# A change to a kernel

A Trainium2 kernel in Tile. Each change is traced through the code before it is run; then its result is given, and at the end why.

## The inputs

From the reference program:

~~~python
D_MODEL = 1024
BATCH = 1
SEQ = 256
DEPTH = 2
CTX_LEN = 256
GRID_W = 64
MIX_WIDTH = D_MODEL
ATTN_HEAD_DIM = 64
ATTN_HEADS = MIX_WIDTH // (2 * ATTN_HEAD_DIM)
ATTN_KV_HEADS = ATTN_HEADS // 4
ATTN_GROUP = ATTN_HEADS // ATTN_KV_HEADS
ATTN_WIDTH = ATTN_HEADS * ATTN_HEAD_DIM
KV_WIDTH = ATTN_KV_HEADS * ATTN_HEAD_DIM
WINDOW = 128
BLOCK = 128
ROPE_BASE = 10000.0
RET_HEADS = 4
RET_WIDTH = MIX_WIDTH - ATTN_WIDTH
RET_V_DIM = RET_WIDTH // RET_HEADS
RET_QK_DIM = RET_V_DIM // 2
RET_QK_WIDTH = RET_HEADS * RET_QK_DIM
CHUNK = 128
IN_WIDTH = ATTN_WIDTH + 2 * KV_WIDTH + 2 * RET_QK_WIDTH + 2 * RET_WIDTH
D_FF = 256 * ((8 * D_MODEL // 3 + 255) // 256)
FFN_RESIDUAL = 0.5
N_MOD = 9
RMS_EPS = 1e-6
GN_EPS = 1e-5
NEG_INF = -1e30
kernel_name = 'hybrid_swa_retention_macaron_dit'
_drawn_inputs = setup_inputs
def setup_inputs(seed: int = 0) -> dict:
    key = jax.random.key(seed)
    ks = jax.random.split(key, 18)
    nrm = jax.random.normal
    f32 = jnp.float32
    base_logit = jnp.log(2.0 ** (5.0 + jnp.arange(RET_HEADS, dtype=f32)) - 1.0)
    return {
        'x': nrm(ks[0], (BATCH, SEQ, D_MODEL), f32),
        'c': nrm(ks[1], (BATCH, D_MODEL), f32),
        'ctx': nrm(ks[2], (BATCH, CTX_LEN, D_MODEL), f32),
        'c_ctx': nrm(ks[3], (D_MODEL,), f32),
        'ada_w': nrm(ks[4], (DEPTH, D_MODEL, N_MOD * D_MODEL), f32) * (0.5 * D_MODEL ** -0.5),
        'ada_b': nrm(ks[5], (DEPTH, N_MOD * D_MODEL), f32) * 0.01,
        'norm_pre': 1.0 + 0.05 * nrm(ks[6], (DEPTH, 3, D_MODEL), f32),
        'norm_post': 1.0 + 0.05 * nrm(ks[7], (DEPTH, 3, D_MODEL), f32),
        'ffn1_wi': nrm(ks[8], (DEPTH, D_MODEL, 2 * D_FF), f32) * D_MODEL ** -0.5,
        'ffn1_wo': nrm(ks[9], (DEPTH, D_FF, D_MODEL), f32) * D_FF ** -0.5,
        'ffn2_wi': nrm(ks[10], (DEPTH, D_MODEL, 2 * D_FF), f32) * D_MODEL ** -0.5,
        'ffn2_wo': nrm(ks[11], (DEPTH, D_FF, D_MODEL), f32) * D_FF ** -0.5,
        'w_in': nrm(ks[12], (DEPTH, D_MODEL, IN_WIDTH), f32) * D_MODEL ** -0.5,
        'w_out': nrm(ks[13], (DEPTH, MIX_WIDTH, D_MODEL), f32) * MIX_WIDTH ** -0.5,
        'attn_sink': 0.5 * nrm(ks[14], (DEPTH, ATTN_HEADS), f32),
        'ret_decay_fwd': base_logit + 0.05 * nrm(ks[15], (DEPTH, RET_HEADS), f32),
        'ret_decay_bwd': base_logit + 0.05 * nrm(ks[16], (DEPTH, RET_HEADS), f32),
        'ret_gn': 1.0 + 0.05 * nrm(ks[17], (DEPTH, RET_WIDTH), f32),
    }
def setup_inputs(seed=0):
    import zlib
    import numpy as np
    out = dict(_drawn_inputs(seed))
    spreads = {}
    factors = {}
    for name, (base, spread) in spreads.items():
        noise = np.random.default_rng([zlib.crc32(name.encode()), seed]).standard_normal(out[name].shape)
        drawn = base * np.exp(spread * noise) if base else spread * noise
        out[name] = jnp.asarray(drawn.astype(out[name].dtype))
    for name, factor in factors.items():
        out[name] = (out[name] * factor).astype(out[name].dtype)
    return out
~~~

## The kernel

This version passes the check below.

~~~python
from contextlib import ExitStack
import concourse.bass as bass
import concourse.tile as tile
from concourse import mybir
from concourse._compat import with_exitstack
from concourse.masks import make_identity
F32 = mybir.dt.float32
R = mybir.dt.float32r
AF = mybir.ActivationFunctionType
ALU = mybir.AluOpType
AX = mybir.AxisListType
P = 128
L = 2
D = 1024
KT = 8
NFF = 22
TOK = 512
LAT = 256
NMOD = 9
RMS_EPS = 1e-6
GN_EPS = 1e-5
NEG = -1e30
@with_exitstack
def hybrid_kernel(ctx: ExitStack, tc: tile.TileContext, A: dict, out: bass.AP):
    nc = tc.nc
    pool = lambda name, bufs, **kw: ctx.enter_context(tc.tile_pool(name=name, bufs=bufs, **kw))
    const = pool("const", 1)
    wp = pool("w", 1)
    act = pool("act", 1)
    t2 = pool("t2", 1)
    ps_p = pool("ps", 8, space=bass.MemoryType.PSUM)
    dram = pool("dram", 1, space=bass.MemoryType.DRAM)
    def psum(shape, name="ps"):
        return ps_p.tile(shape, F32, tag="ps", name=name)
    def t2k(shape, dt=F32, name="t"):
        return t2.tile(shape, dt, tag="t2k", name=name, bufs=24)
    def t4k(shape, dt=F32, name="u"):
        return t2.tile(shape, dt, tag="t4k", name=name, bufs=6)
    def small(shape, name, bufs=4):
        return t2.tile(shape, F32, tag=name, name=name, bufs=bufs)
    ident = const.tile([P, P], F32, name="ident")
    make_identity(nc, ident)
    identr = const.tile([P, P], R, name="identr")
    nc.vector.tensor_copy(identr, ident)
    mhalf = const.tile([P, 4], F32, name="mhalf")
    nc.vector.memset(mhalf, -0.5)
    perm = const.tile([P, 2, P], F32, name="perm")
    trir = const.tile([P, 2, P], R, name="trir")
    gpre = const.tile([P, L, 3, KT], F32, name="gpre")
    rope = const.tile([P, 4, 256], F32, name="rope")
    edge = const.tile([P, 384], F32, name="edge")
    negsink = const.tile([P, L, 8], F32, name="negsink")
    sink = const.tile([P, L, 8], F32, name="sink")
    lg = const.tile([P, L, 2, 4], F32, name="lg")
    lgk = const.tile([P, 4, L, 2, 4], F32, name="lgk")
    shT = const.tile([P, 3, KT, 2], F32, name="shT")
    scT = const.tile([P, 3, KT, 2], F32, name="scT")
    ctile = const.tile([P, KT, 32], F32, name="ctile")
    vz = [const.tile([P, 2, 320], R, name=f"vz{t}") for t in range(4)]
    for v in vz:
        nc.gpsimd.memset(v.bitcast(F32), 0.0)
    h = act.tile([P, 4, D], F32, name="h")
    c_in = small([P, KT, 2], "c_in", 1)
    nc.sync.dma_start(c_in, A["cT"])
    nc.vector.memset(ctile, 0.0)
    nc.scalar.activation(ctile[:, :, 0:2], c_in, AF.Silu)
    for t in range(4):
        nc.gpsimd.dma_start(h[:, t, :], A["tok"][t])
    nc.gpsimd.dma_start(gpre, A["gpre"])
    nc.gpsimd.dma_start(perm, A["perm"])
    tri = t2k([P, 2, P], name="tri")
    nc.gpsimd.dma_start(tri, A["tri"])
    nc.gpsimd.dma_start(sink, A["sink"])
    nc.gpsimd.dma_start(rope, A["rope"])
    nc.gpsimd.dma_start(edge, A["edge"])
    nc.vector.tensor_copy(trir, tri)
    nc.vector.tensor_scalar_mul(negsink, sink, -1.0)
    dec = small([P, 16], "dec", 1)
    nc.gpsimd.dma_start(dec, A["decay"])
    eb = small([P, 16], "eb", 1)
    nc.vector.memset(eb, 2.718281828459045)
    na = small([P, 16], "na", 1)
    nc.vector.tensor_scalar_mul(na, dec, -1.0)
    nc.vector.tensor_tensor(out=na, in0=na, in1=dec, op=ALU.min)
    z = small([P, 16], "z", 1)
    nc.gpsimd.tensor_tensor(out=z, in0=eb, in1=na, op=ALU.pow)
    w = small([P, 16], "wz", 1)
    nc.vector.tensor_scalar_add(w, z, 2.0)
    nc.vector.reciprocal(w, w)
    nc.vector.tensor_mul(w, w, z)
    w2 = small([P, 16], "w2", 1)
    nc.vector.tensor_mul(w2, w, w)
    acc = small([P, 16], "accz", 1)
    nc.vector.tensor_scalar(out=acc, in0=w2, scalar1=1.0 / 19, scalar2=1.0 / 17, op0=ALU.mult, op1=ALU.add)
    for n in (15, 13, 11, 9, 7, 5, 3, 1):
        nc.vector.tensor_mul(acc, acc, w2)
        nc.vector.tensor_scalar_add(acc, acc, 1.0 / n)
    nc.vector.tensor_mul(acc, acc, w)
    nc.vector.tensor_scalar_mul(acc, acc, 2.0)
    nc.vector.tensor_scalar_min(dec, dec, 0.0)
    lgf = lg.rearrange("p l d h -> p (l d h)")
    nc.vector.tensor_sub(lgf, dec, acc)
    for n, v in enumerate((-1.0, 128.0, 256.0, 384.0)):
        nc.vector.tensor_scalar_mul(lgk[:, n].rearrange("p l d h -> p (l d h)"), lgf, v)
    def load_raw(src, shape):
        raw = wp.tile([P, 1024], F32, tag="raw", name="raw", bufs=4)
        n = shape[0] * shape[1]
        nc.sync.dma_start(raw[:, :n], src)
        return raw[:, :n].rearrange("p (a b) -> p a b", a=shape[0])
    def load_w(src, shape):
        raw = load_raw(src, shape)
        hi = wp.tile([P, shape[0], shape[1]], R, tag="whi", name="whi", bufs=3)
        lo = wp.tile([P, shape[0], shape[1]], R, tag="wlo", name="wlo", bufs=3)
        nc.scalar.activation(hi, raw, AF.Copy)
        nc.vector.tensor_sub(lo, raw, hi.bitcast(F32))
        return hi, lo
    def mm3(ps, shi, slo, mhi, mlo, first, last):
        nc.tensor.matmul(ps, lhsT=shi, rhs=mhi, start=first, stop=False)
        nc.tensor.matmul(ps, lhsT=shi, rhs=mlo, start=False, stop=False)
        nc.tensor.matmul(ps, lhsT=slo, rhs=mhi, start=False, stop=last)
    gdram = {}
    def ada_steps(l, m):
        ps = psum([P, 256], "ps_ada")
        for k in range(KT):
            wr = load_raw(A["ada_w"][l, m, k], (1, D))
            for j in range(4):
                nc.tensor.matmul(ps[32 * j:32 * j + 32, :], lhsT=ctile[:, k, :],
                                 rhs=wr[:, 0, 256 * j:256 * j + 256], start=(k == 0), stop=(k == KT - 1))
            yield
        ab = small([P, 256], "ab", 1)
        nc.gpsimd.dma_start(ab, A["ada_b"][l, m])
        mod = small([P, 256], "mod", 1)
        nc.vector.tensor_add(mod, ps, ab)
        sub, kind = divmod(m, 3)
        if kind == 2:
            gp = small([P, 256], "gp", 1)
            nc.gpsimd.dma_start(gp, A["gpost"][l, sub])
            nc.vector.scalar_tensor_tensor(out=mod, in0=mod, scalar=(1.0 if sub == 1 else 0.5), in1=gp,
                                           op0=ALU.mult, op1=ALU.mult)
            gd = dram.tile([P, 256], F32, name=f"gd{l}{m}", tag=f"gd{l}{m}")
            nc.gpsimd.dma_start(gd, mod)
            gdram[l, sub] = gd
        else:
            pt = psum([P, 2, P], "ps_mt")
            for c2 in range(2):
                nc.tensor.transpose(pt[:, c2, :], mod[:, 128 * c2:128 * c2 + 128], ident)
            dst = shT if kind == 0 else scT
            for s in range(2):
                v = pt.rearrange("p c (j r) -> p j c r", r=32)[:, :, :, s]
                o = dst[:, sub, :, s].rearrange("p (j c) -> p j c", c=2)
                if kind == 0:
                    nc.vector.tensor_copy(o, v)
                else:
                    g = gpre[:, l, sub, :].rearrange("p (j c) -> p j c", c=2)
                    nc.vector.scalar_tensor_tensor(out=o, in0=v, scalar=1.0, in1=g, op0=ALU.add, op1=ALU.mult)
        yield
    class Filler:
        def __init__(self):
            self.todo = []
        def add(self, l, ms):
            self.todo += [ada_steps(l, m) for m in ms]
        def step(self, n=1):
            while self.todo and n > 0:
                try:
                    next(self.todo[0])
                    n -= 1
                except StopIteration:
                    self.todo.pop(0)
        def drain(self):
            self.step(10 ** 6)
    ada = Filler()
    def gate_tiles(l, sub, streams):
        g = []
        for s in range(2):
            if s >= streams:
                continue
            gt = t2.tile([P, D], F32, tag=f"gate{s}", name=f"gate{s}", bufs=1)
            gd = gdram[l, sub]
            for j in range(4):
                nc.gpsimd.dma_start(gt[:, 256 * j:256 * j + 256], gd[32 * j + s:32 * j + s + 1, :].to_broadcast([P, 256]))
            g.append(gt)
        return g
    def rstd_of(ss, n, eps, name="rstd", scale=1.0 / D):
        r = small([P, n], name, 6)
        nc.vector.tensor_scalar(out=r, in0=ss, scalar1=scale, scalar2=eps, op0=ALU.mult, op1=ALU.add)
        nc.gpsimd.tensor_tensor(out=r, in0=r, in1=mhalf[:, :n], op=ALU.pow)
        return r
    def pre_norm(l, sub, streams):
        uhi = act.tile([P, KT, TOK], R, tag="uhi", name="uhi")
        ulo = act.tile([P, KT, TOK], R, tag="ulo", name="ulo")
        for s in range(streams):
            xn = []
            for t in (2 * s, 2 * s + 1):
                x = t4k([P, D], name="xn")
                ss = small([P, 1], "ss", 6)
                nc.scalar.activation(x, h[:, t, :], AF.Square, accum_out=ss)
                r = rstd_of(ss, 1, RMS_EPS)
                nc.scalar.activation(x, h[:, t, :], AF.Copy, scale=r)
                xn.append(x)
            for k2 in range(0, KT, 2):
                pt = psum([P, 2, 256], "ps_tr")
                for k in (0, 1):
                    for i in (0, 1):
                        nc.tensor.transpose(pt[:, k, 128 * i:128 * i + 128],
                                            xn[i][:, 128 * (k2 + k):128 * (k2 + k) + 128], ident)
                uf = t2k([P, 2, 256], name="uf")
                cols = slice(256 * s, 256 * s + 256)
                for k in (0, 1):
                    sc, sh = scT[:, sub, k2 + k, s:s + 1], shT[:, sub, k2 + k, s:s + 1]
                    nc.vector.tensor_scalar(out=uf[:, k, :], in0=pt[:, k, :], scalar1=sc, scalar2=sh,
                                            op0=ALU.mult, op1=ALU.add)
                    nc.scalar.activation(uhi[:, k2 + k, cols], uf[:, k, :], AF.Copy)
                nc.vector.tensor_sub(ulo[:, k2:k2 + 2, cols], uf, uhi[:, k2:k2 + 2, cols].bitcast(F32))
        return uhi, ulo
    def post_norm(ys, gates, t):
        x = t4k([P, D], name="pn")
        ss = small([P, 2], "ssy", 6)
        for i in (0, 1):
            nc.scalar.activation(x[:, 512 * i:512 * i + 512], ys[i], AF.Square, accum_out=ss[:, i:i + 1])
        st = small([P, 1], "ssum", 6)
        nc.vector.tensor_add(st, ss[:, 0:1], ss[:, 1:2])
        r = rstd_of(st, 1, RMS_EPS)
        for i in (0, 1):
            c = slice(512 * i, 512 * i + 512)
            nc.vector.scalar_tensor_tensor(out=x[:, c], in0=ys[i], scalar=r, in1=gates[t // 2][:, c],
                                           op0=ALU.mult, op1=ALU.mult)
        nc.vector.tensor_add(h[:, t, :], h[:, t, :], x)
    def ffn(l, name, sub, streams, nfill):
        n = LAT * streams
        nt = n // P
        uhi, ulo = pre_norm(l, sub, streams)
        wi, wo = A[name + "_wi"], A[name + "_wo"]
        g = []
        for f in range(NFF):
            pair = []
            for ab in range(2):
                hi, lo = load_w(wi[l, 2 * f + ab], (KT, P))
                ps = psum([P, n], "ps_up")
                for k in range(KT):
                    mm3(ps, hi[:, k, :], lo[:, k, :], uhi[:, k, :n], ulo[:, k, :n], k == 0, k == KT - 1)
                pair.append(ps)
            gf = t2k([P, n], name="g")
            nc.scalar.activation(gf, pair[0], AF.Silu)
            nc.vector.tensor_mul(gf, gf, pair[1])
            g.append(gf)
            ada.step(nfill * (f + 1) // NFF - nfill * f // NFF)
        gates = gate_tiles(l, sub, streams)
        ys = [[None, None] for _ in range(nt)]
        for half in range(2):
            for t in range(nt):
                ys[t][half] = psum([P, 512], "ps_dn")
            def prep(c):
                hi, lo = load_w(wo[l, half, :, 1024 * c:1024 * c + 1024], (2, 512))
                ghi = t4k([P, 2, n], R, name="ghi")
                glo = t4k([P, 2, n], R, name="glo")
                for i in (0, 1):
                    nc.scalar.activation(ghi[:, i, :], g[2 * c + i], AF.Copy)
                    nc.vector.tensor_sub(glo[:, i, :], g[2 * c + i], ghi[:, i, :].bitcast(F32))
                return hi, lo, ghi, glo
            def mm(c, w4, t):
                hi, lo, ghi, glo = w4
                for i in (0, 1):
                    f = 2 * c + i
                    cs = slice(128 * t, 128 * t + 128)
                    y = ys[t][half]
                    nc.tensor.matmul(y, lhsT=ghi[:, i, cs], rhs=hi[:, i, :], start=(f == 0), stop=False)
                    nc.tensor.matmul(y, lhsT=glo[:, i, cs], rhs=hi[:, i, :], start=False, stop=False)
                    nc.tensor.matmul(y, lhsT=ghi[:, i, cs], rhs=lo[:, i, :], start=False, stop=(f == NFF - 1))
            nc_ = NFF // 2
            for c in range(nc_ - 2):
                w4 = prep(c)
                for t in range(nt):
                    mm(c, w4, t)
            w4a, w4b = prep(nc_ - 2), prep(nc_ - 1)
            for t in range(nt):
                mm(nc_ - 2, w4a, t)
                mm(nc_ - 1, w4b, t)
        for t in range(nt):
            post_norm(ys[t], gates, t)
    def mixer(l, last):
        streams = 1 if last else 2
        nq = LAT * streams
        nt = nq // P
        uhi, ulo = pre_norm(l, 1, 2)
        gates = gate_tiles(l, 1, streams)
        gn = t2.tile([P, 512], F32, tag="gn", name="gn", bufs=1)
        nc.gpsimd.dma_start(gn, A["gn"][:, l, :])
        fill = Filler()
        def proj_T(ct, n, done):
            hi, lo = load_w(A["w_in"][l, ct], (KT, P))
            ps = psum([P, n], "ps_pj")
            for k in range(KT):
                mm3(ps, hi[:, k, :], lo[:, k, :], uhi[:, k, :n], ulo[:, k, :n], k == 0, k == KT - 1)
                if k % 2:
                    yield
            done(ps)
        def proj_tok(c0, n_t, done):
            pss = [psum([P, 512], "ps_pk") for _ in range(n_t)]
            for c in range(4):
                hi, lo = load_w(A["w_in_t"][l, c0, c], (2, 512))
                for t in range(n_t):
                    for i in (0, 1):
                        k = 2 * c + i
                        cs = slice(128 * t, 128 * t + 128)
                        nc.tensor.matmul(pss[t], lhsT=uhi[:, k, cs], rhs=hi[:, i, :], start=(k == 0), stop=False)
                        nc.tensor.matmul(pss[t], lhsT=ulo[:, k, cs], rhs=hi[:, i, :], start=False, stop=False)
                        nc.tensor.matmul(pss[t], lhsT=uhi[:, k, cs], rhs=lo[:, i, :], start=False, stop=(k == KT - 1))
                    yield
            done(pss)
        def roped(ps, n, which, scale=1.0):
            qf = t2k([P, n], name="qf")
            nc.scalar.activation(qf, ps, AF.Copy, scale=scale)
            pp = psum([P, LAT], "ps_pm")
            nc.tensor.matmul(pp, lhsT=perm[:, which, :], rhs=qf[:, :LAT], start=True, stop=True)
            tmp = t2k([P, LAT], name="rt")
            nc.vector.tensor_mul(tmp, pp, rope[:, 2 * which + 1, :])
            nc.vector.tensor_mul(qf[:, :LAT], qf[:, :LAT], rope[:, 2 * which, :])
            nc.vector.tensor_add(qf[:, :LAT], qf[:, :LAT], tmp)
            return qf
        def hi_over_lo(qf, n):
            qe = t2k([P, n], R, name="qe")
            qo = t2k([P, n], R, name="qo")
            nc.scalar.activation(qe[0:64], qf[0:64], AF.Copy)
            nc.vector.tensor_sub(qe[64:128], qf[0:64], qe[0:64].bitcast(F32))
            nc.scalar.activation(qo[64:128], qf[64:128], AF.Copy)
            nc.scalar.activation(qo[0:64], qo[64:128].bitcast(F32), AF.Copy)
            nc.vector.tensor_sub(qo[64:128], qf[64:128], qo[64:128].bitcast(F32))
            return [qe, qo]
        def twice(qf, n):
            r = []
            for par in range(2):
                a, b = 64 * par, 64 * (1 - par)
                zh = t2k([P, n], R, name="zh")
                zl = t2k([P, n], R, name="zl")
                nc.scalar.activation(zh[a:a + 64], qf[a:a + 64], AF.Copy)
                nc.vector.tensor_sub(zl[a:a + 64], qf[a:a + 64], zh[a:a + 64].bitcast(F32))
                nc.scalar.activation(zh[b:b + 64], zh[a:a + 64].bitcast(F32), AF.Copy)
                nc.vector.tensor_copy(zl[b:b + 64], zl[a:a + 64].bitcast(F32))
                r.append((zh, zl))
            return r
        kst, qst = [], []
        def values(ps):
            vf = t2k([P, TOK], name="vf")
            nc.vector.tensor_copy(vf, ps)
            vt = psum([P, 4, P], "ps_vt")
            for t in range(4):
                nc.tensor.transpose(vt[:, t, :], vf[:, 128 * t:128 * t + 128], ident)
                src = vt[:, t, :].rearrange("p (g d) -> p g d", g=2)
                v = vz[t][:, :, 64:320].rearrange("p w (g c) -> p w g c", g=2)
                nc.scalar.activation(v[:, 0, :, 0:64], src, AF.Copy)
                nc.vector.tensor_sub(v[:, 1, :, 0:64], src, v[:, 0, :, 0:64].bitcast(F32))
        mixA = act.tile([P, 4, nq], F32, tag="mixA", name="mixA")
        pT = {}
        def scores(g, qt, hh):
            hd = 4 * g + hh
            k0 = 0 if qt < 2 else LAT
            nk = TOK - k0
            qs = slice(128 * qt, 128 * qt + 128)
            ps = psum([P, nk], "ps_sc")
            nc.tensor.matmul(ps, lhsT=qst[hd][:, qs], rhs=kst[g][0][:, k0:], start=True, stop=False)
            nc.tensor.matmul(ps, lhsT=qst[hd][:, qs], rhs=kst[g][1][:, k0:], start=False, stop=(qt >= 2))
            if qt < 2:
                c0 = 128 * (1 - qt)
                nc.tensor.matmul(ps[:, c0:c0 + 128], lhsT=identr, rhs=trir[:, qt, :], start=False, stop=True)
            mx = small([P, 1], "mx", 6)
            nc.vector.tensor_reduce(out=mx, in_=ps, op=ALU.max, axis=AX.X)
            nc.vector.tensor_scalar(out=mx, in0=mx, scalar1=-0.125, scalar2=negsink[:, l, hd:hd + 1],
                                    op0=ALU.mult, op1=ALU.min)
            p = t2k([P, nk], name="p")
            den = small([P, 2], "den", 6)
            nc.scalar.activation(p, ps, AF.Exp, bias=mx, scale=0.125, accum_out=den[:, 0:1])
            nc.scalar.activation(den[:, 1:2], sink[:, l, hd:hd + 1], AF.Exp, bias=mx)
            rd = small([P, 1], "rd", 6)
            nc.vector.tensor_add(rd, den[:, 0:1], den[:, 1:2])
            nc.vector.reciprocal(rd, rd)
            nc.vector.tensor_scalar_mul(p, p, rd)
            return p
        def weights_T(g, qt, hh, p):
            nkt = 4 if qt < 2 else 2
            if hh < 2:
                pT[g, qt, hh] = [t4k([P, nkt, 2, P], R, name="pT") for _ in range(2)]
            pt = psum([P, nkt, P], "ps_pt")
            for k in range(nkt):
                nc.tensor.transpose(pt[:, k, :], p[:, 128 * k:128 * k + 128], ident)
            ph, pl = pT[g, qt, hh % 2]
            nc.scalar.activation(ph[:, :, hh // 2, :], pt, AF.Copy)
            nc.vector.tensor_sub(pl[:, :, hh // 2, :], pt, ph[:, :, hh // 2, :].bitcast(F32))
        def weighted(g, qt):
            k0 = 0 if qt < 2 else 2
            po = psum([P, 2, P], "ps_po")
            steps = [(k, par, w) for par in range(2) for k in range(4 - k0) for w in range(3)]
            for i, (k, par, w) in enumerate(steps):
                c0 = 128 * g + 64 * (1 - par)
                nc.tensor.matmul(po, lhsT=vz[k0 + k][:, int(w == 1), c0:c0 + 128],
                                 rhs=pT[g, qt, par][int(w == 2)][:, k], start=(i == 0), stop=(i == len(steps) - 1))
            nc.vector.tensor_copy(mixA[:, 2 * g:2 * g + 2, 128 * qt:128 * qt + 128], po)
        def keys(ps):
            kst.extend(twice(roped(ps, TOK, 0), TOK))
        def queries(ps):
            qst.extend(hi_over_lo(roped(ps, nq, 0), nq))
        fill.todo = [proj_T(4, TOK, keys), proj_T(0, nq, queries), proj_T(5, TOK, values), proj_T(1, nq, queries)]
        fill.drain()
        qrs, krs, vr, sg = [], [], [], []
        def ret_values(pss):
            for ps in pss:
                v2 = t4k([P, 4, 2, P], R, name="vr")
                src = ps.rearrange("p (h e) -> p h e", h=4)
                nc.scalar.activation(v2[:, :, 0, :], src, AF.Copy)
                nc.vector.tensor_sub(v2[:, :, 1, :], src, v2[:, :, 0, :].bitcast(F32))
                vr.append(v2)
        def ret_gates(pss):
            for ps in pss:
                s_ = t2k([P, 512], name="sg")
                nc.scalar.activation(s_, ps, AF.Silu)
                nc.vector.tensor_mul(s_, s_, gn)
                sg.append(s_)
        fill.todo = [proj_T(2, nq, queries), proj_T(3, nq, queries)]
        fill.todo += [proj_T(6 + pr, nq, lambda ps: qrs.extend(twice(roped(ps, nq, 1), nq))) for pr in range(2)]
        fill.todo += [proj_T(8 + pr, TOK, lambda ps: krs.extend(hi_over_lo(roped(ps, TOK, 1, scale=0.125), TOK)))
                      for pr in range(2)]
        fill.todo += [proj_tok(1, nt, ret_gates)]
        pieces = 24 + 4 * nt
        heads = [(g, qt, hh) for g in range(2) for qt in range(nt) for hh in range(4)]
        ahead = 2
        ps_ = {}
        for i in range(len(heads) + ahead + 1):
            if i < len(heads):
                if heads[i][0] == 1:
                    while len(qst) < 8:
                        fill.step()
                ps_[i] = scores(*heads[i])
            fill.step(pieces * (i + 1) // len(heads) - pieces * i // len(heads))
            j = i - ahead
            if 0 <= j < len(heads):
                weights_T(*heads[j], ps_.pop(j))
            j -= 1
            if j >= 0 and heads[j][2] == 3:
                weighted(*heads[j][:2])
        fill.drain()
        def decay(hd):
            lf, lb = lg[:, l, 0, hd:hd + 1], lg[:, l, 1, hd:hd + 1]
            k = lambda n, d: lgk[:, n, l, d, hd:hd + 1]
            a1 = t2k([P, 384], name="a1")
            a2 = t2k([P, 384], name="a2")
            nc.vector.tensor_scalar(out=a1, in0=edge, scalar1=0.0, scalar2=lf, op0=ALU.max, op1=ALU.mult)
            nc.vector.tensor_scalar(out=a2, in0=edge, scalar1=0.0, scalar2=k(0, 1), op0=ALU.min, op1=ALU.mult)
            nc.vector.tensor_add(a1, a1, a2)
            dt = t2k([P, 384], name="dt")
            nc.scalar.activation(dt, a1, AF.Exp)
            wt = t2k([P, 2, 256], name="wt")
            wb = t2k([P, 2, 256], name="wb")
            for b in range(2):
                nc.scalar.activation(wt[:, b, :], edge[:, 128:384], AF.Exp, scale=lf, bias=k(2 - b, 0))
                nc.scalar.activation(wb[:, b, :], edge[:, 128:384], AF.Exp, scale=k(0, 1), bias=k(2 + b, 1))
            nc.vector.tensor_add(wt, wt, wb)
            return (dt[:, 128:384], dt[:, 0:256]), (wt[:, 0, :], wt[:, 1, :])
        ret_p = {}
        def ret_scores(hd):
            ks, (zh, zl) = krs[hd], qrs[hd]
            dt, wt = decay(hd)
            for s in range(streams):
                q0 = LAT * s
                both = []
                for k0, mask in [(0, dt), (LAT, wt)] if s == 0 else [(LAT, dt)]:
                    ps = psum([P, 2, 256], "ps_rs")
                    for b in range(2):
                        st = ks[:, k0 + 128 * b:k0 + 128 * b + 128]
                        nc.tensor.matmul(ps[:, b, :], lhsT=st, rhs=zh[:, q0:q0 + 256], start=True, stop=False)
                        nc.tensor.matmul(ps[:, b, :], lhsT=st, rhs=zl[:, q0:q0 + 256], start=False, stop=True)
                    pm = t2k([P, 2, 256], name="pm")
                    for b in range(2):
                        nc.vector.tensor_mul(pm[:, b, :], ps[:, b, :], mask[b])
                    hi = t2k([P, 2, 256], R, name="pmh")
                    lo = t2k([P, 2, 256], R, name="pml")
                    nc.scalar.activation(hi, pm, AF.Copy)
                    nc.vector.tensor_sub(lo, pm, hi.bitcast(F32))
                    both += [(x[:, b, :], k0 // P + b) for b in range(2) for x in (hi, lo)]
                ret_p[hd, s] = both
        ret_y = {}
        def ret_out(hd):
            for s in range(streams):
                both = ret_p.pop((hd, s))
                for i in range(2):
                    qt = 2 * s + i
                    py = psum([P, 2, P], "ps_ry")
                    for n_, (pp, kt) in enumerate(both):
                        nc.tensor.matmul(py, lhsT=pp[:, 128 * i:128 * i + 128], rhs=vr[kt][:, hd], start=(n_ == 0),
                                         stop=(n_ == len(both) - 1))
                    y = small([P, P], "yr", 5)
                    y2 = small([P, P], "yr2", 2)
                    nc.scalar.activation(y2, py[:, 1, :], AF.Copy)
                    nc.vector.tensor_add(y, py[:, 0, :], y2)
                    st = small([P, 6], "bst", 4)
                    mv = small([P, 2], "bmv", 4)
                    nc.vector.bn_stats(out=st, in_=y)
                    nc.vector.bn_aggr(out=mv, in_=st)
                    r = rstd_of(mv[:, 1:2], 1, GN_EPS, scale=1.0)
                    nc.vector.tensor_scalar(out=y, in0=y, scalar1=mv[:, 0:1], scalar2=r, op0=ALU.subtract, op1=ALU.mult)
                    nc.vector.tensor_mul(y, y, sg[qt][:, 128 * hd:128 * hd + 128])
                    ret_y[hd, qt] = y
        def ret_T(hd):
            po = psum([P, nq], "ps_ro")
            for qt in range(nt):
                nc.tensor.transpose(po[:, 128 * qt:128 * qt + 128], ret_y.pop((hd, qt)), ident)
            nc.scalar.activation(mhi[:, 4 + hd, :nq], po, AF.Copy)
            nc.vector.tensor_sub(mlo[:, 4 + hd, :nq], po, mhi[:, 4 + hd, :nq].bitcast(F32))
        fill.todo = [proj_tok(0, 4, ret_values)]
        ret_scores(0)
        fill.step(8)
        ret_scores(1)
        fill.drain()
        mhi = act.tile([P, KT, TOK], R, tag="uhi", name="mhi")
        mlo = act.tile([P, KT, TOK], R, tag="ulo", name="mlo")
        ys = [[None, None] for _ in range(nt)]
        def wout(half, cs_):
            if cs_[0] == 0:
                for t in range(nt):
                    ys[t][half] = psum([P, 512], "ps_wo")
            for c in cs_:
                hi, lo = load_w(A["w_out"][l, half, :, 1024 * c:1024 * c + 1024], (2, 512))
                for t in range(nt):
                    ts_ = slice(128 * t, 128 * t + 128)
                    for i in (0, 1):
                        k = 2 * c + i
                        y = ys[t][half]
                        nc.tensor.matmul(y, lhsT=mhi[:, k, ts_], rhs=hi[:, i, :], start=(k == 0), stop=False)
                        nc.tensor.matmul(y, lhsT=mlo[:, k, ts_], rhs=hi[:, i, :], start=False, stop=False)
                        nc.tensor.matmul(y, lhsT=mhi[:, k, ts_], rhs=lo[:, i, :], start=False, stop=(k == KT - 1))
                    yield
        for k in range(4):
            nc.scalar.activation(mhi[:, k, :nq], mixA[:, k, :], AF.Copy)
            nc.vector.tensor_sub(mlo[:, k, :nq], mixA[:, k, :], mhi[:, k, :nq].bitcast(F32))
        fill.todo = [wout(0, (0, 1))]
        ret_out(0)
        for hd in range(4):
            if hd + 2 < 4:
                ret_scores(hd + 2)
            if hd + 1 < 4:
                ret_out(hd + 1)
            fill.step(nt // 2)
            ret_T(hd)
        fill.todo += [wout(0, (2, 3)), wout(1, (0, 1, 2, 3))]
        fill.drain()
        for t in range(nt):
            post_norm(ys[t], gates, t)
    ada.add(0, (1, 0))
    ada.drain()
    for l in range(L):
        last = l == L - 1
        if l == 0:
            ada.add(0, (2, 4, 3, 5, 7, 6, 8))
            ffn(l, "ffn1", 0, 2, 63)
        else:
            ada.add(1, (2, 4, 3, 5, 7, 6, 8))
            ffn(l, "ffn1", 0, 2, 63)
        ada.drain()
        mixer(l, last)
        if not last:
            ada.add(1, (1, 0))
        ffn(l, "ffn2", 2, 1 if last else 2, 18)
        ada.drain()
    for t in range(2):
        nc.sync.dma_start(out[128 * t:128 * t + 128, :], h[:, t, :])
def _constants(np):
    f = np.float32
    base = f(10000.0)
    inv = base ** (-np.arange(16, dtype=f) / f(16))
    row = np.repeat(np.arange(4, dtype=f), 64)[:, None] * inv
    col = np.tile(np.arange(64, dtype=f), 4)[:, None] * inv
    invr = base ** (-np.linspace(0.0, 1.0, 32, dtype=f))
    ar = np.arange(256, dtype=f)[:, None] * invr
    d = np.arange(128) % 64
    rope = np.zeros((128, 4, 256), f)
    perm = np.zeros((128, 2, 128), f)
    for p in range(128):
        a = (row if d[p] < 32 else col)[:, d[p] % 16]
        rope[p, 0] = np.cos(a)
        rope[p, 1] = np.sin(a) if d[p] % 32 >= 16 else -np.sin(a)
        perm[p - d[p] + d[p] // 32 * 32 + (d[p] + 16) % 32, 0, p] = 1
        a = ar[:, d[p] % 32]
        rope[p, 2] = np.cos(a)
        rope[p, 3] = np.sin(a) if d[p] >= 32 else -np.sin(a)
        perm[p - d[p] + (d[p] + 32) % 64, 1, p] = 1
    edge = (np.arange(384)[None, :] - 128 - np.arange(128)[:, None]).astype(f)
    i, j = np.arange(128)[:, None], np.arange(128)[None, :]
    tri = np.stack([np.where(j <= i, 0, NEG), np.where(j >= i, 0, NEG)], 1).astype(f)
    return {"rope": rope, "perm": perm, "edge": edge, "tri": tri}
def _layout(np, inp):
    c = np.ascontiguousarray
    a = dict(_constants(np))
    a["tok"] = c(np.concatenate([inp["x"].reshape(256, D), inp["ctx"].reshape(256, D)]).reshape(4, 128, D))
    a["cT"] = c(np.stack([inp["c"].reshape(D), inp["c_ctx"].reshape(D)], -1).reshape(KT, 128, 2).transpose(1, 0, 2))
    a["ada_w"] = c(inp["ada_w"].reshape(L, KT, 128, NMOD, D).transpose(0, 3, 1, 2, 4))
    def rows(v):
        out = np.zeros(v.shape[:-1] + (4, 32, 256), v.dtype)
        out[..., 0, :] = out[..., 1, :] = v.reshape(v.shape[:-1] + (4, 256))
        return c(out.reshape(v.shape[:-1] + (128, 256)))
    a["ada_b"] = rows(inp["ada_b"].reshape(L, NMOD, D))
    a["gpost"] = rows(inp["norm_post"])
    a["gpre"] = c(inp["norm_pre"].reshape(L, 3, KT, 128).transpose(3, 0, 1, 2))
    for n in ("ffn1", "ffn2"):
        wi = inp[n + "_wi"].reshape(L, KT, 128, 2, NFF, 128).transpose(0, 4, 3, 2, 1, 5)
        a[n + "_wi"] = c(wi).reshape(L, 2 * NFF, 128, 1024)
        wo = inp[n + "_wo"].reshape(L, NFF, 128, 2, 512).transpose(0, 3, 2, 1, 4)
        a[n + "_wo"] = c(wo).reshape(L, 2, 128, NFF * 512)
    w = inp["w_in"]
    ct = w[:, :, :1280].reshape(L, KT, 128, 10, 128).transpose(0, 3, 2, 1, 4)
    a["w_in"] = c(ct).reshape(L, 10, 128, 1024)
    wt = w[:, :, 1280:].reshape(L, 4, 2, 128, 2, 512).transpose(0, 4, 1, 3, 2, 5)
    a["w_in_t"] = c(wt).reshape(L, 2, 4, 128, 1024)
    a["w_out"] = c(inp["w_out"].reshape(L, KT, 128, 2, 512).transpose(0, 3, 2, 1, 4)).reshape(L, 2, 128, KT * 512)
    a["sink"] = c(np.broadcast_to(inp["attn_sink"][None], (128, L, 8)))
    dec = np.stack([inp["ret_decay_fwd"], inp["ret_decay_bwd"]], 1).reshape(1, L * 8)
    a["decay"] = c(np.broadcast_to(dec, (128, L * 8)))
    a["gn"] = c(np.broadcast_to(inp["ret_gn"][None], (128, L, 512)))
    return a
def kernel(**inputs):
    import numpy as np
    import concourse.bacc as bacc
    from concourse.bass_utils import run_bass_kernel_spmd as run
    arrays = _layout(np, {k: np.asarray(v) for k, v in inputs.items()})
    nc = bacc.Bacc("TRN2", target_bir_lowering=False, num_devices=1)
    aps = {n: nc.dram_tensor("in_" + n, a.shape, mybir.dt.from_np(a.dtype), kind="ExternalInput").ap()
           for n, a in arrays.items()}
    out = nc.dram_tensor("out_h", (LAT, D), F32, kind="ExternalOutput").ap()
    with tile.TileContext(nc, schedule_with_timeline_sim=True) as tc:
        hybrid_kernel(tc, aps, out)
    r = run(nc, [{"in_" + n: a for n, a in arrays.items()}], core_ids=[0])
    return r.results[0]["out_h"].reshape(1, LAT, D)
~~~

## The check

Each version is built for the chip and then run in the instruction-level simulator with its race detector on. The run must end, and the outputs must be finite and agree with the reference within bounds. A version can fail by a data race, a semaphore race, a deadlock, NaN or inf, wrong values, a read of memory that it has not written, or a refusal by the build. The simulator fills memory that was never written with NaN and refuses most reads of bytes that still belong to an earlier tile. Tile gives a tile its slot at its first write; tiles of one tag take their slots in the order in which the code first writes them, while other ready work may be reordered; a deadlock over slots is found when the kernel is built.

## Change 1, to the kernel above

~~~diff
--- before.py
+++ after.py
@@ -133,7 +133,7 @@
         nc.vector.tensor_add(mod, ps, ab)
         sub, kind = divmod(m, 3)
         if kind == 2:
-            gp = small([P, 256], "gp", 1)
+            gp = small([P, 256], "ab", 1)
             nc.gpsimd.dma_start(gp, A["gpost"][l, sub])
             nc.vector.scalar_tensor_tensor(out=mod, in0=mod, scalar=(1.0 if sub == 1 else 0.5), in1=gp,
                                            op0=ALU.mult, op1=ALU.mult)
@@ -171,14 +171,11 @@
     ada = Filler()
     def gate_tiles(l, sub, streams):
         g = []
-        for s in range(2):
-            if s >= streams:
-                continue
-            gt = t2.tile([P, D], F32, tag=f"gate{s}", name=f"gate{s}", bufs=1)
-            gd = gdram[l, sub]
-            for j in range(4):
-                nc.gpsimd.dma_start(gt[:, 256 * j:256 * j + 256], gd[32 * j + s:32 * j + s + 1, :].to_broadcast([P, 256]))
-            g.append(gt)
+        for s in range(streams):
+            gt = t2.tile([P, 4, 256], F32, tag=f"gate{s}", name=f"gate{s}", bufs=1)
+            rows = gdram[l, sub].rearrange("(j r) c -> r j c", r=32)
+            nc.sync.dma_start(gt, rows[s:s + 1].to_broadcast([P, 4, 256]))
+            g.append(gt.rearrange("p j c -> p (j c)"))
         return g
     def rstd_of(ss, n, eps, name="rstd", scale=1.0 / D):
         r = small([P, n], name, 6)
@@ -195,7 +192,7 @@
                 ss = small([P, 1], "ss", 6)
                 nc.scalar.activation(x, h[:, t, :], AF.Square, accum_out=ss)
                 r = rstd_of(ss, 1, RMS_EPS)
-                nc.scalar.activation(x, h[:, t, :], AF.Copy, scale=r)
+                nc.vector.tensor_scalar_mul(x, h[:, t, :], r)
                 xn.append(x)
             for k2 in range(0, KT, 2):
                 pt = psum([P, 2, 256], "ps_tr")
@@ -207,24 +204,24 @@
                 cols = slice(256 * s, 256 * s + 256)
                 for k in (0, 1):
                     sc, sh = scT[:, sub, k2 + k, s:s + 1], shT[:, sub, k2 + k, s:s + 1]
-                    nc.vector.tensor_scalar(out=uf[:, k, :], in0=pt[:, k, :], scalar1=sc, scalar2=sh,
-                                            op0=ALU.mult, op1=ALU.add)
-                    nc.scalar.activation(uhi[:, k2 + k, cols], uf[:, k, :], AF.Copy)
+                    nc.scalar.activation(uf[:, k, :], pt[:, k, :], AF.Identity, scale=sc, bias=sh)
+                nc.vector.tensor_copy(uhi[:, k2:k2 + 2, cols], uf)
                 nc.vector.tensor_sub(ulo[:, k2:k2 + 2, cols], uf, uhi[:, k2:k2 + 2, cols].bitcast(F32))
         return uhi, ulo
-    def post_norm(ys, gates, t):
-        x = t4k([P, D], name="pn")
-        ss = small([P, 2], "ssy", 6)
-        for i in (0, 1):
-            nc.scalar.activation(x[:, 512 * i:512 * i + 512], ys[i], AF.Square, accum_out=ss[:, i:i + 1])
+    def post_half(y, gates, t, half):
+        junk = small([P, 512], "junk", 1)
+        ss = small([P, 1], "ssy", 12)
+        nc.scalar.activation(junk, y, AF.Square, accum_out=ss)
+        x = t2k([P, 512], name="x")
+        nc.vector.tensor_mul(x, y, gates[t // 2][:, 512 * half:512 * half + 512])
+        return ss, x
+    def post_norm(parts, t):
         st = small([P, 1], "ssum", 6)
-        nc.vector.tensor_add(st, ss[:, 0:1], ss[:, 1:2])
+        nc.vector.tensor_add(st, parts[0][0], parts[1][0])
         r = rstd_of(st, 1, RMS_EPS)
         for i in (0, 1):
-            c = slice(512 * i, 512 * i + 512)
-            nc.vector.scalar_tensor_tensor(out=x[:, c], in0=ys[i], scalar=r, in1=gates[t // 2][:, c],
-                                           op0=ALU.mult, op1=ALU.mult)
-        nc.vector.tensor_add(h[:, t, :], h[:, t, :], x)
+            hh = h[:, t, 512 * i:512 * i + 512]
+            nc.vector.scalar_tensor_tensor(out=hh, in0=parts[i][1], scalar=r, in1=hh, op0=ALU.mult, op1=ALU.add)
     def ffn(l, name, sub, streams, nfill):
         n = LAT * streams
         nt = n // P
@@ -232,23 +229,24 @@
         wi, wo = A[name + "_wi"], A[name + "_wo"]
         g = []
         for f in range(NFF):
-            pair = []
-            for ab in range(2):
-                hi, lo = load_w(wi[l, 2 * f + ab], (KT, P))
-                ps = psum([P, n], "ps_up")
-                for k in range(KT):
-                    mm3(ps, hi[:, k, :], lo[:, k, :], uhi[:, k, :n], ulo[:, k, :n], k == 0, k == KT - 1)
-                pair.append(ps)
+            w4 = [load_w(wi[l, 2 * f + ab], (KT, P)) for ab in range(2)]
             gf = t2k([P, n], name="g")
-            nc.scalar.activation(gf, pair[0], AF.Silu)
-            nc.vector.tensor_mul(gf, gf, pair[1])
+            spans = [(LAT * s, LAT * s + LAT) for s in range(streams)] if f == 0 else [(0, n)]
+            for c0, c1 in spans:
+                ps = [psum([P, c1 - c0], "ps_up") for _ in range(2)]
+                order = [(k, ab) for k in range(KT) for ab in range(2)] if f == 0 else \
+                        [(k, ab) for ab in range(2) for k in range(KT)]
+                for k, ab in order:
+                    hi, lo = w4[ab]
+                    mm3(ps[ab], hi[:, k, :], lo[:, k, :], uhi[:, k, c0:c1], ulo[:, k, c0:c1], k == 0, k == KT - 1)
+                nc.scalar.activation(gf[:, c0:c1], ps[0], AF.Silu)
+                nc.vector.tensor_mul(gf[:, c0:c1], gf[:, c0:c1], ps[1])
             g.append(gf)
             ada.step(nfill * (f + 1) // NFF - nfill * f // NFF)
         gates = gate_tiles(l, sub, streams)
-        ys = [[None, None] for _ in range(nt)]
+        parts = [[None, None] for _ in range(nt)]
         for half in range(2):
-            for t in range(nt):
-                ys[t][half] = psum([P, 512], "ps_dn")
+            ys = [psum([P, 512], "ps_dn") for _ in range(nt)]
             def prep(c):
                 hi, lo = load_w(wo[l, half, :, 1024 * c:1024 * c + 1024], (2, 512))
                 ghi = t4k([P, 2, n], R, name="ghi")
@@ -262,21 +260,21 @@
                 for i in (0, 1):
                     f = 2 * c + i
                     cs = slice(128 * t, 128 * t + 128)
-                    y = ys[t][half]
-                    nc.tensor.matmul(y, lhsT=ghi[:, i, cs], rhs=hi[:, i, :], start=(f == 0), stop=False)
-                    nc.tensor.matmul(y, lhsT=glo[:, i, cs], rhs=hi[:, i, :], start=False, stop=False)
-                    nc.tensor.matmul(y, lhsT=ghi[:, i, cs], rhs=lo[:, i, :], start=False, stop=(f == NFF - 1))
-            nc_ = NFF // 2
-            for c in range(nc_ - 2):
+                    nc.tensor.matmul(ys[t], lhsT=ghi[:, i, cs], rhs=hi[:, i, :], start=(f == 0), stop=False)
+                    nc.tensor.matmul(ys[t], lhsT=glo[:, i, cs], rhs=hi[:, i, :], start=False, stop=False)
+                    nc.tensor.matmul(ys[t], lhsT=ghi[:, i, cs], rhs=lo[:, i, :], start=False, stop=(f == NFF - 1))
+            n_c = NFF // 2
+            for c in range(n_c - 2):
                 w4 = prep(c)
                 for t in range(nt):
                     mm(c, w4, t)
-            w4a, w4b = prep(nc_ - 2), prep(nc_ - 1)
+            tail = [(c, prep(c)) for c in (n_c - 2, n_c - 1)]
             for t in range(nt):
-                mm(nc_ - 2, w4a, t)
-                mm(nc_ - 1, w4b, t)
-        for t in range(nt):
-            post_norm(ys[t], gates, t)
+                for c, w4 in tail:
+                    mm(c, w4, t)
+                parts[t][half] = post_half(ys[t], gates, t, half)
+                if half:
+                    post_norm(parts[t], t)
     def mixer(l, last):
         streams = 1 if last else 2
         nq = LAT * streams
@@ -486,8 +484,8 @@
                     for n_, (pp, kt) in enumerate(both):
                         nc.tensor.matmul(py, lhsT=pp[:, 128 * i:128 * i + 128], rhs=vr[kt][:, hd], start=(n_ == 0),
                                          stop=(n_ == len(both) - 1))
-                    y = small([P, P], "yr", 5)
-                    y2 = small([P, P], "yr2", 2)
+                    y = small([P, P], "yr", 4)
+                    y2 = small([P, P], "yr2", 1)
                     nc.scalar.activation(y2, py[:, 1, :], AF.Copy)
                     nc.vector.tensor_add(y, py[:, 0, :], y2)
                     st = small([P, 6], "bst", 4)
@@ -511,26 +509,40 @@
         fill.drain()
         mhi = act.tile([P, KT, TOK], R, tag="uhi", name="mhi")
         mlo = act.tile([P, KT, TOK], R, tag="ulo", name="mlo")
-        ys = [[None, None] for _ in range(nt)]
-        def wout(half, cs_):
-            if cs_[0] == 0:
+        ys = {}
+        parts = [[None, None] for _ in range(nt)]
+        def wout(half, first, tail):
+            if first:
                 for t in range(nt):
-                    ys[t][half] = psum([P, 512], "ps_wo")
-            for c in cs_:
-                hi, lo = load_w(A["w_out"][l, half, :, 1024 * c:1024 * c + 1024], (2, 512))
+                    ys[t, half] = psum([P, 512], "ps_wo")
+            def mm(c, w2, t):
+                hi, lo = w2
+                ts_ = slice(128 * t, 128 * t + 128)
+                for i in (0, 1):
+                    k = 2 * c + i
+                    y = ys[t, half]
+                    nc.tensor.matmul(y, lhsT=mhi[:, k, ts_], rhs=hi[:, i, :], start=(k == 0), stop=False)
+                    nc.tensor.matmul(y, lhsT=mlo[:, k, ts_], rhs=hi[:, i, :], start=False, stop=False)
+                    nc.tensor.matmul(y, lhsT=mhi[:, k, ts_], rhs=lo[:, i, :], start=False, stop=(k == KT - 1))
+            load = lambda c: load_w(A["w_out"][l, half, :, 1024 * c:1024 * c + 1024], (2, 512))
+            for c in first:
+                w2 = load(c)
                 for t in range(nt):
-                    ts_ = slice(128 * t, 128 * t + 128)
-                    for i in (0, 1):
-                        k = 2 * c + i
-                        y = ys[t][half]
-                        nc.tensor.matmul(y, lhsT=mhi[:, k, ts_], rhs=hi[:, i, :], start=(k == 0), stop=False)
-                        nc.tensor.matmul(y, lhsT=mlo[:, k, ts_], rhs=hi[:, i, :], start=False, stop=False)
-                        nc.tensor.matmul(y, lhsT=mhi[:, k, ts_], rhs=lo[:, i, :], start=False, stop=(k == KT - 1))
+                    mm(c, w2, t)
+                    yield
+            if tail:
+                ws = [(c, load(c)) for c in tail]
+                for t in range(nt):
+                    for c, w2 in ws:
+                        mm(c, w2, t)
+                    parts[t][half] = post_half(ys[t, half], gates, t, half)
+                    if half:
+                        post_norm(parts[t], t)
                     yield
         for k in range(4):
             nc.scalar.activation(mhi[:, k, :nq], mixA[:, k, :], AF.Copy)
             nc.vector.tensor_sub(mlo[:, k, :nq], mixA[:, k, :], mhi[:, k, :nq].bitcast(F32))
-        fill.todo = [wout(0, (0, 1))]
+        fill.todo = [wout(0, (0, 1), ())]
         ret_out(0)
         for hd in range(4):
             if hd + 2 < 4:
@@ -539,10 +551,8 @@
                 ret_out(hd + 1)
             fill.step(nt // 2)
             ret_T(hd)
-        fill.todo += [wout(0, (2, 3)), wout(1, (0, 1, 2, 3))]
+        fill.todo += [wout(0, (), (2, 3)), wout(1, (0, 1), (2, 3))]
         fill.drain()
-        for t in range(nt):
-            post_norm(ys[t], gates, t)
     ada.add(0, (1, 0))
     ada.drain()
     for l in range(L):
~~~

### Trace

1. The hunks in order.
 - `gp` moves to tag `"ab"`, one slot, same [P, 256].
 - `gate_tiles` becomes one sync DMA per stream, from DRAM `gd` into [P, 4, 256].
 - `pre_norm` scales on vector, applies Identity with AP scale and bias on scalar, and makes `uhi` by a vector copy.
 - `post_half`/`post_norm` add tag `junk` (1 slot) and `ssy` with 12 slots, and take `x` from `t2k`.
 - The ffn up loop splits f = 0 by stream. The down loop uses a per-half `ys` and calls `post_half` at the tail.
 - `yr` goes 5 to 4 and `yr2` goes 2 to 1.
 - `wout` is split into `first` and `tail`, with dictionary `ys[t, half]`.

2. Does `gp` block on `ab`? `nc.vector.tensor_add(mod, ps, ab)` is the last read of `ab` and waits for nothing of `gp`. The next step's `ab` waits for the `scalar_tensor_tensor` that reads `gp`. The chain runs forward only, so it closes.

3. Gate DMA. `rows` has shape [32, 4, 256], and element (s, j, c) is row 32j+s of `gd`. The broadcast source is DRAM with steps 0, 8192, 1. Column 256j+c of the gate equals the old layout. All 128 rows of `gd` come from `mod`, whose `ps` rows are written by four M = 32 matmuls. A repeated source is permitted by the Trainium skill's DMA page. The wait on the write of `gd` is generated from the DRAM tile's dependency. Closed.

4. `pre_norm`. `AF.Identity` takes [P, 1] SBUF scale and bias, and input from PSUM, which ScalarE may read; it computes scale·x+shift as before. `uf` is fully written for k = 0 and 1 before the copy. The float32r copy has shape [P, 2, 256] on both sides, and `ulo` subtracts the value actually stored. Closed.

5. SBUF total, in bytes per partition.
 - const: 512+512+32+1024+1024+192+4096+1536+64+64+64+256+192+192+1024+10240 = 21024.
 - w: 16384+12288+12288 = 40960.
 - act: 16384·3+8192 = 57344.
 - t2: `t2k` 49152, `t4k` 24576, setup smalls 512, `ab`+`mod` 2048, gates 8192, `gn` 2048, tiny statistics (32-byte slots) 1536, `yr` 2048, `yr2` 512, `bst`+`bmv` 256, `junk` 2048 = 92928.
 - The sum is 212256 against about 212,800. It fits by about 550 bytes.

6. ffn up loop. At f = 0 with two streams, `ps` takes two tiles per span, and `ps[ab]` starts at k = 0 and stops at k = 7. The two interleaved groups lie in different tiles, so in different banks, and neither start clears the other's bits. `gf` is written on 0:256 and then 256:512. At f = 21 there is one span (0, n). Closed.

7. ffn down loop: do 22 `g` tiles plus 4 held `x` tiles exceed 24 `t2k` slots? At half 0, `x` for t = 0 and 1 take slots 23 and 24. `x` for t = 2 must wait for a `g`. `g[0]` and `g[1]` are last read by `prep(0)` of half 1. That needs a third `whi`/`wlo` slot (two are held by the tail) and two of six `t4k` slots (four are held). It needs neither `x` nor a new PSUM bank. Once it has run, two `g` slots are free, and `x` for t = 2 and 3 take them. By t = 0 of half 1 all `g` are released. PSUM holds at most 4 + 4 `ys`. `ssy` holds at most 8 of 12. This closes, provided other ready work may overtake, which the stated rule gives.

8. `wout`. For nt = 4, `wout(0, (0, 1), ())` yields 8 times, and the loop makes 4 × `fill.step(2)` = 8 steps. Start is at k = 0 (c = 0), and stop at k = 7 (c = 3, in the tail after all `ret_T`). `ys[t, 0]` persists in the dictionary when `first` is empty. `post_norm` runs at half 1, when both `parts` exist. Values agree with the old formula, (y·gate)·r + h. Closed.

9. `yr` with 4 slots, layer 0, nt = 4. `ret_out(hd)` makes four `y` tiles, and each stays live until `nc.tensor.transpose(po[...], ret_y.pop((hd, qt)), ident)` in `ret_T(hd)`. `ret_out(0)` fills all four. Then `ret_out(1)` comes before `ret_T(0)` in the code. Its first write of `y` is `nc.vector.tensor_add(y, py[:, 0, :], y2)`, which waits for a slot. That add is also the last read of `py`, so each waiting `y` pins a PSUM bank. Does `ret_T(0)` still get a bank for `po`? In `ps` order:
 - `py` of head 1: 4 banks, none released;
 - `fill.step(2)`: first writes of `ys[0,0]` and `ys[1,0]`, 2 banks;
 - `po` of `ret_T(0)`: the 7th of 8.
 It fits. The transposes free the four `yr` slots, and head 1 completes.

10. Second trip, hd = 1. `ret_scores(3)` takes and releases its banks first. Then come, in tag order:
 - `ys[0,0]` and `ys[1,0]` still held, since their groups stop only in the tail: 2 banks;
 - `ret_out(2)`: `py` for qt 0 to 3, 4 banks;
 - `fill.step(2)`: steps 3 and 4 of `wout`, first writes of `ys[2,0]` and `ys[3,0]`, 2 banks;
 - `po` of `ret_T(1)`: a 9th.
 Can any of the eight be released? The `ys` cannot before the tail of `wout(0, (), (2, 3))`, which needs `mhi` rows 4 to 7 from `ret_T`. The first `py` needs `y` of head 2, which needs a `yr` slot. All four are held by `ret_y[1, 0..3]`, freed only by the transposes into `po`. So `po` waits for `py`, `py` for `y`, `y` for `yr`, and `yr` for `po`.

11. Can reordering escape? `po` cannot be first written before the `py` and `ys` tiles ahead of it in tag `ps`, and `y` of head 2 cannot be placed without a slot. With the passing count of five, one `y` of head 2 is placed and its `py` is released. The banks are then 4 `ys` + 3 `py` + 1 `po` = 8, exactly full. That count confirms the arithmetic, and four slots miss it by one bank.

12. `yr2` with one slot: alone it only serialises `y2`, each freed by its own add. In the blocked state it holds the first `y2` and adds no further edge.

13. Weighing. Numerics, operands, space and the `t2k` pressure all close. The cycle among `po`, `py`, `y` and the `yr` slots in layer 0 at hd = 1 does not depend on timing, because slots follow code order. The forecast is a deadlock over slots, found when the kernel is built.

Verdict before the run: it deadlocks (chance of passing: 4 in 100).

### Result

The version deadlocked.

~~~text
DeadlockException: Deadlock detected!
Tile ab_7431 (needed by I-7432, InstDMACopy from kernel.py::131) is waiting for a slot of tag 'ab' (without tag= or offset=, a tile's tag is its name) of pool 't2' (bufs=1); all of that tag's slots are held by ab_6658.
Tile gate0_7440 (needed by I-7441, InstDMACopy from kernel.py::177) is waiting for a slot of tag 'gate0' (without tag= or offset=, a tile's tag is its name) of pool 't2' (bufs=1); all of that tag's slots are held by gate0_3256.
Tile gate1_7442 (needed by I-7443, InstDMACopy from kernel.py::177) is waiting for a slot of tag 'gate1' (without tag= or offset=, a tile's tag is its name) of pool 't2' (bufs=1); all of that tag's slots are held by gate1_3258.
Tile yr2_5289 (needed by I-5290, InstActivation from kernel.py::489) is waiting for a slot of tag 'yr2' (without tag= or offset=, a tile's tag is its name) of pool 't2' (bufs=1); all of that tag's slots are held by yr2_5267.
Tile yr_5266 (needed by I-5269, InstTensorTensor from kernel.py::490) is waiting for a slot of tag 'yr' (without tag= or offset=, a tile's tag is its name) of pool 't2' (bufs=4); all of that tag's slots are held by yr_5107, yr_5129, yr_5147, yr_5165.
Tile ps_ro_5349 (needed by I-5350, InstMatmult from kernel.py::502) is waiting for a slot of tag 'ps' of pool 'ps' (bufs=8); all of that tag's slots are held by ps_ry_5257, ps_ry_5279, ps_ry_5301, ps_ry_5319, ps_wo_5178, ps_wo_5179, ps_wo_5180, ps_wo_5181.
Tile whi_5596 (needed by I-5598, InstActivation from kernel.py::114) is waiting for a slot of tag 'whi' (without tag= or offset=, a tile's tag is its name) of pool 'w' (bufs=3); all of that tag's slots are held by whi_5482, whi_5488, whi_5566.
Tile raw_5848 (needed by I-5849, InstDMACopy from kernel.py::108) is waiting for a slot of tag 'raw' (without tag= or offset=, a tile's tag is its name) of pool 'w' (bufs=4); all of that tag's slots are held by raw_5594, raw_5624, raw_5630, raw_5842.
[cut]
~~~

## Trying a fix

Step 10 found this fault. The message ties to it: `ps_ro_5349` lacks a bank behind four `ps_ry` and four `ps_wo`, while `yr_5266` waits for `yr_5107` to `yr_5165`. The count 4 for `yr` set it off; a fifth slot releases one `ps_ry`.

~~~diff
--- before.py
+++ after.py
@@ -485,5 +485,5 @@
                         nc.tensor.matmul(py, lhsT=pp[:, 128 * i:128 * i + 128], rhs=vr[kt][:, hd], start=(n_ == 0),
                                          stop=(n_ == len(both) - 1))
-                    y = small([P, P], "yr", 4)
+                    y = small([P, P], "yr", 5)
                     y2 = small([P, P], "yr2", 1)
                     nc.scalar.activation(y2, py[:, 1, :], AF.Copy)
~~~

With five `yr` slots the first add of head 2 completes and frees its `py` and the single `yr2` slot; four `ys`, three `py` and `po` then fill eight banks. Head 3 meets the same count. The space total rises by 512 to 212768 bytes, just below about 212,800, so an uncounted reservation could refuse it. The held `x` tiles in `t2k` may hide a second fault, but their releases close on a recount. Chance of passing: 84 in 100.

The patched version passed the check.

The pass confirms that five `yr` slots cure the fault for the check and that one `yr2` slot is enough beside them; the patched version was not run on a chip. No order is added. The patch gives up only the cut of `yr` to four slots, 512 bytes per partition. The space totals are the document's own: the pass shows that the tiles fit, but not the margin.

## Why change 1 failed

The text of the check gives the rule: a tile gets its slot at its first write, and tiles of one tag are first written in code order. A later `po` therefore cannot overtake the `py` tiles ahead of it. What protected these lines before was the fifth `yr` slot: with four outputs of one head still live, the next head could place one `y` and hand back one bank.

On a chip. The build stops while the instructions are being ordered, so no program exists and nothing reaches a chip.

The trace in hindsight. The forecast was right. Steps 9 to 11 decided it, and they hold. The space sum of step 5 recounts to 212256 bytes, about 550 below about 212,800. Step 12's view of `yr2` fits the message, where yr2_5267 holds the single slot behind the blocked add: the wait of yr2_5289 hangs on the cycle and is no part of it; the patched version keeps `yr2` at 1. Step 7 relied on the stated freedom of ready work to be reordered. Its `t2k` arrangement, the `ab` sharing of step 2 and the gate DMA of step 3 are unchanged in the patched version, so the pass settles them for the check.

To carry over. When a change lowers the slots of a tile whose write releases a PSUM bank, count the open banks in code order on each loop trip, including accumulators kept across trips. Check that the tile whose write frees the slots can still get a bank.
